# A change to a kernel

A Trainium2 kernel in raw Bass. Each change is traced through the code before it is run; then its result is given, and at the end why.

## The inputs

From the reference program:

~~~python
D_MODEL = 1024
BATCH = 1
SEQ = 512
DEPTH = 2
CHUNK = 64
RMS_EPS = 1e-6
S5_WIDTH = 512
S5_GROUP_CH = 16
S5_GROUPS = S5_WIDTH // S5_GROUP_CH
S5_STATE = 64
ML_HEADS = 4
ML_HEAD_DIM = 128
ML_WIDTH = ML_HEADS * ML_HEAD_DIM
ML_CONV = 4
AB_IN = S5_WIDTH + 3 * ML_WIDTH
AB_OUT = S5_WIDTH + ML_WIDTH
SWA_Q_HEADS = 16
SWA_KV_HEADS = 2
SWA_GROUP = SWA_Q_HEADS // SWA_KV_HEADS
SWA_HEAD_DIM = 64
SWA_WINDOW = 128
SWA_WIN_CHUNKS = SWA_WINDOW // CHUNK
SWA_QKV = (SWA_Q_HEADS + 2 * SWA_KV_HEADS) * SWA_HEAD_DIM
N_REL_BUCKETS = 32
REL_MAX_DIST = 128
D_FF = 2816
FFN_CONV = 3
N_EVEN = (DEPTH + 1) // 2
N_ODD = DEPTH // 2
kernel_name = 'hybrid_s5_mlstm_swa_convffn'
~~~

The reference program's inputs, by name, type and shape:

~~~text
x: float32 [1, 512, 1024]
rel_bias: float32 [32, 16]
norm_mix_g: float32 [2, 1024]
norm_ffn_g: float32 [2, 1024]
norm_final_g: float32 [1024]
ffn_w_up: float32 [2, 1024, 5632]
ffn_conv_w: float32 [2, 3, 2816]
ffn_conv_b: float32 [2, 2816]
ffn_w_down: float32 [2, 2816, 1024]
ab_w_in: float32 [1, 1024, 2048]
s5_log_dt: float32 [1, 32]
s5_a_re: float32 [1, 32, 64]
s5_a_im: float32 [1, 32, 64]
s5_b_re: float32 [1, 32, 64, 16]
s5_b_im: float32 [1, 32, 64, 16]
s5_c_re: float32 [1, 32, 16, 64]
s5_c_im: float32 [1, 32, 16, 64]
s5_d: float32 [1, 512]
s5_w_glu: float32 [1, 512, 512]
ml_conv_w: float32 [1, 4, 512]
ml_conv_b: float32 [1, 512]
ml_w_q: float32 [1, 4, 128, 128]
ml_w_k: float32 [1, 4, 128, 128]
ml_w_gates: float32 [1, 1536, 8]
ml_b_gates: float32 [1, 8]
ml_norm_g: float32 [1, 512]
ab_w_out: float32 [1, 1024, 1024]
swa_w_qkv: float32 [1, 1024, 1280]
swa_b_qkv: float32 [1, 1280]
swa_sinks: float32 [1, 16]
swa_w_o: float32 [1, 1024, 1024]
~~~

## The kernel

This version passes the check below. Parts that the changes do not touch are left out, as marked.

~~~python
from contextlib import ExitStack
import numpy as np
import concourse.bass as bass
from concourse import mybir
P = 128
SEQ = 512
DM = 1024
KB = DM // P
D_FF = 2816
FJ = D_FF // P
HEADS = 4
SB = SEQ // P
GROUPS, GCH, STATE = 32, 16, 64
# ... lines 14 to 30 left out
T_UP = [27, 113]
T_DN = [T_UP[0] + 2 * FJ, T_UP[1] + 2 * FJ]
T_QKV = T_DN[0] + 3 * KB
NQKV = 10
# ... lines 35 to 37 left out
O_IN, O_QK, O_O, O_GLU, O_OUT = 0, 12, 16, 20, 24
O_UP = [32, 102]
O_DN = [O_UP[0] + 2 * FJ, O_UP[1] + 2 * FJ]
O_QKV = O_DN[0] + KB
O_WO = O_QKV + NQKV
assert O_WO + KB == O_UP[1]
RAWS, RING = 2, 4
IN_BANK = (0, 1, 2, 3, 4, 5, 6, 0, 1, 2, 3, 0, 1, 2, 3, 0, 1, 2, 3, 0)
COLS = {}
def _col(name, n):
    COLS[name] = (sum(w for _, w in COLS.values()), n)
for _n, _w in (("g_mix0", KB), ("g_ffn0", KB), ("g_mix1", KB), ("g_ffn1", KB), ("g_fin", KB),
               ("fw0", 4 * FJ), ("fw1", 4 * FJ), ("mlw", 4 * HEADS), ("mlb", HEADS), ("mlg", HEADS),
               ("bqkv", NQKV), ("sink", QH // 2), ("bgate", 1), ("ddiag", GROUPS),
               ("ldt", PAIRS), ("are", PAIRS), ("aim", PAIRS), ("wg", 12 * 8), ("selg", 8)):
    _col(_n, _w)
NCOL = sum(w for _, w in COLS.values())
OUT_TILES = [T_YA, T_YA, T_YA + 1, T_YA + 1] + [T_OUT + k for k in range(4)]
OUT_SPLITS = [None, T_YA + RING, None, T_YA + 1 + RING] + [T_OUT + k + RING for k in range(4)]
WO_TILES = [T_WO + m for m in range(KB)]
WO_SPLITS = [T_WO + m + RING for m in range(KB)]
ITEMS = 2 * KB
# ... lines 60 to 67 stand in the diff
    def __init__(self, sem):
        self.sem, self.n, self.i, self.per = sem, 0, None, 0
    def up(self, ins):
        ins.then_inc(self.sem, 1)
# ... lines 72 to 74 left out
    def enter(self, i, per):
        self.i, self.per, self.base = i, per, self.n
    def leave(self, iters):
        assert self.n - self.base == self.per, (self.n - self.base, self.per)
        self.i, self.n = None, self.base + self.per * iters
def build(nc, wstream, xT, params, bc, consts, band, outT, u_scratch):
# ... lines 81 to 83 left out
    def sem(name):
        return ctx.enter_context(nc.semaphore(name))
    top = [nc.sbuf_base + (-nc.sbuf_base) % 64]
    def at(name, shape, offset, dt=f32):
        return nc.alloc_sbuf_tensor_at(name, shape, dt, offset=offset)
# ... lines 89 to 94 left out
    raw = sb("raw", [P, RAWS, 8 * P])
    whi = sb("whi", [P, RING, 8 * P], f32r)
    wlo = sb("wlo", [P, RING, 8 * P], f32r)
    xn_at = top[0]
    xhi = sb("xhi", [P, KB, SEQ], f32r)
    xlo = sb("xlo", [P, KB, SEQ], f32r)
# ... lines 101 to 103 left out
    mean_w = sb("mean_w", [P, P])
    rstd = sb("rstd", [P, SEQ])
    sq = sb("sq", [P, 2, SEQ])
    ssum_at = top[0]
    ssum = sb("ssum", [P, SEQ])
    warm = sb("warm", [P, 1])
    prm = sb("prm", [P, NCOL + 1])
    def col(name, j=0, parts=P):
        o = COLS[name][0] + j
        return prm[0:parts, o:o + 1]
    def cols(name, parts=P):
        o, n = COLS[name]
        return prm[0:parts, o:o + n]
    base = top[0]
# ... lines 118 to 127 left out
    ahi, alo, gpad, cbuf, sbuf, vbuf, abuf = plan(
# ... lines 129 to 146 left out
    xin = at("xin", [P, KB, SEQ], m1_at)
# ... lines 148 to 163 left out
    ebuf = at("ebuf", [P, SB, SEQ], xn_at + 8 * 2048)
    nmrow = at("nmrow", [HEADS, 2, SEQ], ssum_at - 4096)
    qk2, aj2 = plan(("qk2", [P, 2 * PAIRS, SUP], f32), ("aj2", [P, 2 * PAIRS, SUP], f32), start=ssum_at)
    tail = sigo_at + 8192 + size([P, 2, PAIRS, NCH + 1]) + 2048
    bcp, xpad, cacc, xcf, ptmp, sm, qq, acol = plan(
        ("bcp", [P, 4, PAIRS * GCH], f32), ("xpad", [P, 3 + SEQ], f32), ("cacc", [P, SEQ], f32),
        ("xcf", [P, SEQ], f32), ("ptmp", [P, 4, 256], f32), ("sm", [P, 40, PAIRS], f32),
        ("qq", [P, 2, SUP, PAIRS], f32), ("acol", [P, SB, HEADS], f32), start=tail)
    pt_at = tail + 4096 + 2112 + 2 * 2048
    rtmp = at("rtmp", [P, 2, 2, PAIRS, GCH], tail + 4096 + 2112)
    lf = at("lf", [HEADS, SEQ], tail + 4096)
    st1 = at("st1", [P, 2 * PAIRS, SUP], pt_at)
    st2 = at("st2", [P, 2 * PAIRS, SUP], pt_at + 1024)
    fre, fim = ff[:, 0, :, :], ff[:, 1, :, :]
    gre, gim = gg[:, 0, :, :], gg[:, 1, :, :]
    (aq, akd, avT, vwin, bandsb, sbuf2, pbuf, ptb, ohi, olo, st) = plan(
        ("aq", [P, 8, SEQ], f32), ("akd", [P, 2, WIN + SEQ], f32), ("avT", [P, WIN + SEQ], f32),
        ("vwin", [P, NC, P], f32), ("bandsb", [P, 8, P], f32), ("sbuf2", [P, 2, 4, KW], f32),
# ... lines 182 to 195 stand in the diff
    mean_done, rstd_done, rms_done = sem("mean_done"), sem("rstd_done"), sem("rms_done")
    xhi_done, xlo_done = sem("xhi_done"), sem("xlo_done")
    dve_step, act_step, pool_step = sem("dve_step"), sem("act_step"), sem("pool_step")
    conv_done, silu_done, a_done, ahi_done, alo_done = (sem(n) for n in (
        "conv_done", "silu_done", "a_done", "ahi_done", "alo_done"))
# ... lines 201 to 206 left out
    dt_done, g_built, lam_sq = sem("dt_done"), sem("g_built"), sem("lam_sq")
# ... lines 208 to 227 left out
    kt_copied, kt_ready = sem("kt_copied"), sem("kt_ready")
    kdup_in = sem("kdup_in")
    qkv_done, vwin_ready, vwin_copied = sem("qkv_done"), sem("vwin_ready"), sem("vwin_copied")
    asc_ready, asc_read, asc_done, aexp_done, anorm_done, apt_ready, apt_copied, ao_ready = (sem(n) for n in (
# ... lines 232 to 239 stand in the diff
            eng.wait_ge(tile_used, t[1] * t[2] + used_count(t[0]))
        elif t == T_QK:
            eng.wait_ge(qk_ready, 8)
        elif t in (T_GLU, T_GLU + 1):
            eng.wait_ge(glu_ready, 2 * (t - T_GLU + 1))
        else:
            eng.wait_ge(tile_used, used_count(t))
# ... lines 247 to 257 stand in the diff
            sp.dma_start(raw[:, s, :], wstream[t]).then_inc(raw_in[s], 16)
        def loads(t0, t1):
            with sp.Fori(t0 // 2, t1 // 2) as r:
                need0, need1 = sp.snap(r * 2 - 1), sp.snap(r * 2)
                sp.wait_ge(lo_done, need0)
# ... lines 263 to 269 stand in the diff
        sp.wait_ge(out_freed, 4)
        sp.dma_start(u_scratch.rearrange("m p s c -> p m (s c)"), uperm[:, :, :]).then_inc(u_saved, 16)
        load(9, 1, 8)
        sp.wait_ge(u_saved, 16)
        for s in range(CH):
            src = u_scratch.rearrange("m (g i) s c -> i (m g) s c", i=GCH)[:, :, CH - 1 - s, :]
            sp.dma_start(uc[s * GCH:(s + 1) * GCH, :, :], src).then_inc(u_back, 16)
        for t in range(10, 20):
            load(t, t % RAWS, t - 1)
        sp.wait_ge(k_final, 1)
        sp.wait_ge(toep_clear, 1)
        for t in range(CH):
            sp.dma_start(toep[(CH - 1 - t) * GCH:P, t, :, :],
# ... lines 283 to 285 left out
        sp.wait_ge(yb_done, HEADS)
        sp.wait_ge(galo_done, 4)
        sp.dma_start(h[:, :, :], xT).then_inc(x_back, 16)
        load(22, 0, 21)
        load(T_OUT, 1, T_OUT - 1)
        loads(T_OUT + 1, T_QKV + 5)
        sp.wait_ge(tile_used, used_count(T_DN[0] + 3 * KB - 1))
        sp.dma_start(bandsb[:, :, :], band).then_inc(band_in, 16)
        loads(T_QKV + 5, T_QKV + 7)
        sp.wait_ge(qkv_done, 1)
        sp.dma_start(akd[AHD:P, 0, WIN:], akd[0:AHD, 0, WIN:]).then_inc(kdup_in, 16)
# ... lines 297 to 309 stand in the diff
        G = nc.gpsimd
        def do(ins):
            steps.up(ins)
        def settle():
            pool.wait_ge(pool_step, steps.value())
        G.memset(ones[:, :], 1.0)
        G.memset(prm[:, NCOL:NCOL + 1], EPS)
        G.memset(mean_w[:, :], 1.0 / DM).then_inc(consts_set, 1)
        G.memset(xpad[:, 0:3], 0.0)
        G.memset(xs[:, :, :, 0:1], 0.0).then_inc(pads_set, 1)
# ... lines 320 to 322 left out
        def add_square(n, m):
            pool.wait_ge(sq_done, n + 1)
            if m == 0:
                pool.wait_ge(mean_done, n // KB)
                G.tensor_copy(ssum[:, :], sq[:, m % 2, :]).then_inc(acc_done, 1)
            else:
                pool.wait_ge(acc_done, n)
                G.tensor_tensor(ssum[:, :], ssum[:, :], sq[:, m % 2, :], ALU.add).then_inc(acc_done, 1)
        pool.wait_ge(params_in, 16)
# ... lines 332 to 362 left out
        G.tensor_tensor(den, Tt[:, 0, :], Tt[:, 1, :], ALU.add).then_inc(lam_sq, 1)
        pool.wait_ge(dt_done, 1)
# ... lines 365 to 404 left out
        def g_step(s, src, br, bi, last=None):
# ... lines 406 to 410 left out
            steps.up(ins) if last is None else ins.then_inc(last, 1)
# ... lines 412 to 434 left out
        G.tensor_scalar(neg, neg, -1.0, None, ALU.mult).then_inc(g_built, 1)
        pool.wait_ge(mean_done, 1)
# ... lines 437 to 447 left out
        G.tensor_scalar(i2[:, 0, :, :], i2[:, 1, :, :], -1.0, None, ALU.mult).then_inc(prep_done, 1)
# ... lines 449 to 478 left out
        G.memset(xs[:, 0, :, 0:1], 0.0).then_inc(scan_done, 1)
        sum_squares(1)
        sum_squares(2)
        for w in range(2 * NC):
            p4 = pbuf[:, w % 4, :, 0:KW - 1]
            pool.wait_ge(asum_inv, w + 1)
            G.tensor_tensor(p4, p4, st[:, w % 4, 2, :].unsqueeze(2).to_broadcast([P, 4, P]),
                            ALU.mult).then_inc(anorm_done, 1)
# ... lines 487 to 496 stand in the diff
        A = nc.scalar.activation
        def split_hi(t, i=0, per=0):
            act.wait_ge(raw_in[t % RAWS], i * (8 * per) + 16 * (t // RAWS + 1))
            if t >= RING:
                wait_tile_used(act, (t - RING, i, per) if per else t - RING)
            A(whi[:, t % RING, :], raw[:, t % RAWS, :], ACT.Copy).then_inc(hi_done, 1)
        def square(src, n, slot, i=0, per=0):
# ... lines 504 to 524 stand in the diff
        root_mean_square(0)
        for t in range(1, 12):
            if 4 <= t < 8:
                m = t - 4
                split_hi(t + RING)
# ... lines 530 to 534 left out
                A(xchi[:, m, :], xcf[:, :], ACT.Copy).then_inc(xchi_done, 1)
            else:
                split_hi(t + RING)
        for b in range(8):
            act.wait_ge(m1_ready, b + 1)
            dst = (m1re if b < 4 else m1im)[:, 4 * (b % 4):4 * (b % 4) + 4, :]
            A(dst, bank[4 + b % 4][:, :].rearrange("p (j q) -> p j q", q=P), ACT.Copy).then_inc(m1_copied, 1)
        act.wait_ge(s5in_ready, 2)
        for hd in range(HEADS):
            act.wait_ge(qk_ready, HEADS + hd + 1)
            A(kT[:, hd, :], bank[IN_BANK[O_QK + hd]][:, :], ACT.Copy).then_inc(k_evac, 1)
# ... lines 546 to 552 left out
        for hd in range(HEADS):
            act.wait_ge(vtok_ready, hd + 1)
            A(vtok[:, hd, :, :], bank[5 + hd % 3][:, :].rearrange("p (s v) -> p s v", v=P),
              ACT.Copy).then_inc(vtok_copied, 1)
# ... lines 557 to 560 left out
        A(lf[:, :], lf[:, :], ACT.Exp, scale=-1.0).then_inc(expf_done, 1)
        act.wait_ge(expf_done, 1)
        A(lf[:, :], lf[:, :], ACT.Ln, bias=1.0).then_inc(lnf_done, 1)
        split_hi(T_O + 1 + RING)
        act.wait_ge(k_ready, 1)
        A(kt[:, :], bank[7][:, :], ACT.Copy).then_inc(kt_copied, 1)
        act.wait_ge(sum_rows, 1)
        A(nmrow[:, 1, :], nmrow[:, 1, :], ACT.Exp, scale=-2.0).then_inc(emrow_done, 1)
        split_hi(T_O + 2 + RING)
        for m in range(4):
            if m == 3:
                split_hi(T_O + 3 + RING)
            act.wait_ge(out_freed, O_O + m + 1)
            A(sigo[:, m, :], sigo[:, m, :], ACT.Sigmoid).then_inc(sigo_done, 1)
        act.preload_act_table_set("natural_log_exp_and_others")
        def decay(hd, s):
# ... lines 577 to 579 left out
            A(ebuf[:, s, P * s:], bank[2][:, P * s:], ACT.Exp, bias=acol[:, s, hd:hd + 1]).then_inc(e_done, 1)
        def head_squares(hd):
# ... lines 582 to 584 left out
            A(hsq[:, :], bank[NUM_BANK[hd]][:, :], ACT.Square).then_inc(hsq_done, 1)
            if hd >= 2:
                act.wait_ge(yb_done, hd - 1)
            A(dsq[:, hd % 2, :], bank[NUM_BANK[hd] + 1][:, :], ACT.Square, scale=DEN_SCALE ** 0.5).then_inc(dsq_done, 1)
        def head_factor(hd):
# ... lines 590 to 592 left out
            A(dsq[:, hd % 2, :], dsq[:, hd % 2, :], ACT.Exp, scale=-0.5).then_inc(hfac_done, 1)
        def head_hi(hd):
            act.wait_ge(o_scaled, hd + 1)
            A(xhi[:, 4 + hd, :], hb[:, hd % 2, :], ACT.Copy).then_inc(ybhi_done, 1)
        def s5_output(q):
            act.wait_ge(y_ready, q + 1)
            A(ysb[:, q // 2, :, 4 * (q % 2):4 * (q % 2) + 4, :].rearrange("p t j i -> p j t i"),
              bank[q % 2][:, :].rearrange("p (j t i) -> p j t i", t=CH, i=GCH), ACT.Copy).then_inc(y_copied, 1)
        def s5_gelu(half):
# ... lines 602 to 607 left out
            for m in (2 * half, 2 * half + 1):
                A(xhi[:, m, :], ga[:, m, :], ACT.Copy).then_inc(gahi_done, 1)
# ... lines 610 to 633 left out
        def gated_hi(m):
            act.wait_ge(out_freed, O_GLU + m + 1)
            A(xhi[:, m, :], yaf[:, m, :], ACT.Copy).then_inc(yahi_done, 1)
# ... lines 637 to 645 left out
        def residual_squares(splits, o0, n, g):
            for m in range(KB):
                if m < KB - 1 and splits[m]:
                    split_hi(splits[m])
                if m == KB - 1 and n == 1:
                    for b in range(KB - 1):
                        act.wait_ge(x_free, b + 1)
                        A(xhi[:, b, :], h[:, b, :], ACT.Copy, scale=col(g, b)).then_inc(xhi_done, 1)
                act.wait_ge(out_freed, o0 + m + 1)
                if m == KB - 1 or n == 3:
                    A(xhi[:, m, :], h[:, m, :], ACT.Copy, scale=col(g, m)).then_inc(xhi_done, 1)
                square(h[:, m, :], KB * n + m, m % 2)
            split_hi(splits[-1])
        def mlp(l):
            t0, d0 = T_UP[l], T_DN[l]
            with act.Fori(0, FJ // 2) as i:
                for jj in range(2):
                    j = FJ * l + jj
                    split_hi(t0 + 2 * jj + RING, i, 4)
                    split_hi(t0 + 2 * jj + 1 + RING, i, 4)
                    act.wait_ge(conv_done, i * 2 + (j + 1))
                    A(sbuf[:, :], cbuf[:, :], ACT.Silu).then_inc(silu_done, 1)
                    act.wait_ge(a_done, i * 2 + (j + 1))
                    A(ahi[:, i * 2 + jj, :], abuf[:, :], ACT.Copy).then_inc(ahi_done, 1)
            n = 1 + 2 * l + 1
            def down(i, last):
# ... lines 672 to 682 stand in the diff
                            o = COLS["g_mix1"][0] + m
                            A(xhi[:, i * 4 + m, :], h[:, i * 4 + m, :], ACT.Copy,
                              scale=prm[:, bass.ds(i * 4 + o, 1)]).then_inc(xhi_done, 1)
            if l == 0:
                with act.Fori(0, 2) as i:
                    down(i, False)
            else:
                down(0, False)
                down(1, True)
        residual_squares(OUT_SPLITS, O_OUT, 1, "g_ffn0")
        root_mean_square(1)
        mlp(0)
        root_mean_square(2)
# ... lines 696 to 703 left out
        def item_probs(v):
# ... lines 705 to 707 left out
            A(ptb[:, v % 2, :], bank[6][:, :], ACT.Copy).then_inc(apt_copied, 1)
        def item_hi(v):
            act.wait_ge(ao_ready, v + 1)
            A(ohi[:, v // 2, 256 * (v % 2):256 * (v % 2) + 256], bank[7][:, 0:256], ACT.Copy).then_inc(ohi_done, 1)
        for m in range(3):
            split_hi(T_QKV + m + RING)
            if m == 1:
                for b in range(2):
                    act.wait_ge(vwin_ready, b + 1)
                    A(vwin[:, 4 * b:4 * b + 4, :], bank[4 + b][:, :].rearrange("p (c v) -> p c v", v=P),
                      ACT.Copy).then_inc(vwin_copied, 1)
        for s in range(ITEMS + 3):
# ... lines 720 to 723 left out
            if s < ITEMS:
                item_exp(s)
            if s % 2 and s < 14:
                split_hi(T_QKV + 3 + s // 2 + RING)
# ... lines 728 to 734 stand in the diff
        V = nc.vector
        def settle():
            dve.wait_ge(dve_step, steps.value())
        def split_lo(t, i=0, per=0):
            dve.wait_ge(hi_done, i * per + (t + 1))
            V.tensor_tensor(wlo[:, t % RING, :], raw[:, t % RAWS, :], whi[:, t % RING, :].bitcast(f32),
                            ALU.subtract).then_inc(lo_done, 1)
        def operand_lo(src, g, k, m):
            dve.wait_ge(xhi_done, KB * k + m + 1)
            V.scalar_tensor_tensor(out=xlo[:, m, :], in0=src[:, m, :], scalar=col(g, m),
                                   in1=xhi[:, m, :].bitcast(f32), op0=ALU.mult,
                                   op1=ALU.subtract).then_inc(xlo_done, 1)
        def row_factor(n):
# ... lines 748 to 762 stand in the diff
                dve.wait_ge(acc_done, m)
                V.tensor_tensor(ssum[:, :], ssum[:, :], sq[:, m % 2, :], ALU.add).then_inc(acc_done, 1)
            else:
                V.tensor_copy(ssum[:, :], sq[:, 0, :]).then_inc(acc_done, 1)
        wait_tile_used(dve, 0)
        split_lo(RING)
        dve.wait_ge(lam_sq, 1)
        V.reciprocal(sm[:, 9, :], sm[:, 9, :]).then_inc(s5_recip, 1)
        row_factor(0)
# ... lines 772 to 775 left out
        def g_step(s):
# ... lines 777 to 779 left out
            part = slice(s * GCH, (s + 1) * GCH)
            steps.up(V.tensor_tensor(gg[:, 0, :, part], gtmp[:, 0, 0], gtmp[:, 1, 1], ALU.subtract))
            V.tensor_tensor(gg[:, 1, :, part], gtmp[:, 0, 1], gtmp[:, 1, 0], ALU.add).then_inc(g_mid, 1)
# ... lines 783 to 785 left out
        def read_out(s):
# ... lines 787 to 789 left out
            part = slice(s * GCH, (s + 1) * GCH)
            steps.up(V.tensor_tensor(ff[:, 0, :, part], rtmp[:, 0, 0], rtmp[:, 1, 1], ALU.add))
            V.tensor_tensor(ff[:, 1, :, part], rtmp[:, 0, 1], rtmp[:, 1, 0], ALU.subtract).then_inc(f_done, 1)
            settle()
            dve.wait_ge(f_done, s + 1)
        for t in range(12):
# ... lines 796 to 802 left out
            if t < 4:
                V.tensor_tensor(uperm[:, m, :].rearrange("p (s c) -> p c s", s=CH),
                                src[:, :].rearrange("p (c s) -> p c s", s=CH),
                                rstd[:, :].rearrange("p (c s) -> p c s", s=CH), ALU.mult).then_inc(out_freed, 1)
            elif t < 8:
                V.tensor_tensor(xpad[:, 3:], src[:, :], rstd[:, :], ALU.mult).then_inc(out_freed, 1)
                dve.wait_ge(out_freed, t + 1)
# ... lines 810 to 822 left out
                V.tensor_tensor(xclo[:, m, :], xcf[:, :], xchi[:, m, :].bitcast(f32),
                                ALU.subtract).then_inc(xclo_done, 1)
            else:
                if m == 0:
                    dve.wait_ge(u_saved, 16)
                V.tensor_tensor(vT[:, m, :], src[:, :], rstd[:, :], ALU.mult).then_inc(out_freed, 1)
# ... lines 829 to 834 left out
        for hd in range(HEADS):
            dve.wait_ge(qk_ready, hd + 1)
            dve.wait_ge(s5in_ready, 2) if hd == 0 else None
            V.tensor_copy(qT[:, hd, :], bank[IN_BANK[O_QK + hd]][:, :]).then_inc(out_freed, 1)
# ... lines 839 to 848 left out
        def out_gate(m):
            wait_tile_used(dve, T_O + m)
            V.tensor_tensor(sigo[:, m, :], bank[IN_BANK[O_O + m]][:, :], rstd[:, :], ALU.mult).then_inc(out_freed, 1)
# ... lines 852 to 854 left out
        V.tensor_scalar(g8[:, :], bank[4][0:104, :], col("bgate", 0, 104), None, ALU.add).then_inc(gates_copied, 1)
# ... lines 856 to 858 left out
        steps.up(V.scalar_tensor_tensor(out=lf[:, :], in0=bank[5][0:HEADS, :], scalar=0.0, in1=lf[:, :],
                                        op0=ALU.min, op1=ALU.subtract))
# ... lines 861 to 869 left out
        V.tensor_tensor(nmrow[:, 1, :], lf[:, :], fcum[:, :], ALU.add).then_inc(sum_rows, 1)
# ... lines 871 to 879 left out
        V.tensor_tensor(ksb[0:GCH, :, :], ksb[0:GCH, :, :], skip, ALU.add).then_inc(k_final, 1)
# ... lines 881 to 906 left out
        def head_sum(hd):
            dve.wait_ge(hms_ready, hd + 1)
            dve.wait_ge(floor_done, hd + 1)
            V.tensor_tensor(dsq[:, hd % 2, :], dsq[:, hd % 2, :], bank[3][:, :], ALU.add).then_inc(hms_added, 1)
# ... lines 911 to 914 left out
        def head_lo(hd):
            dve.wait_ge(ybhi_done, hd + 1)
            V.tensor_tensor(xlo[:, 4 + hd, :], hb[:, hd % 2, :], xhi[:, 4 + hd, :].bitcast(f32),
                            ALU.subtract).then_inc(yb_done, 1)
# ... lines 919 to 941 left out
        for m in range(4):
            dve.wait_ge(gahi_done, m + 1)
            V.tensor_tensor(xlo[:, m, :], ga[:, m, :], xhi[:, m, :].bitcast(f32),
                            ALU.subtract).then_inc(galo_done, 1)
        def gated_lo(m):
            dve.wait_ge(yahi_done, m + 1)
            V.tensor_tensor(xlo[:, m, :], yaf[:, m, :], xhi[:, m, :].bitcast(f32),
                            ALU.subtract).then_inc(ya_done, 1)
        def gated(m):
            dve.wait_ge(glusig_done, m + 1)
            V.tensor_tensor(yaf[:, m, :].rearrange("p (c s) -> p c s", s=CH),
                            ga[:, m, :].rearrange("p (s c) -> p c s", s=CH),
                            gsig[:, m, :].rearrange("p (s c) -> p c s", s=CH), ALU.mult).then_inc(out_freed, 1)
# ... lines 955 to 966 left out
        def residual(tiles, splits, o0, g, n):
            for m in range(KB):
                if m == KB - 1 and n == 1:
                    dve.wait_ge(out_freed, o0 + KB - 1)
# ... lines 971 to 975 left out
                V.tensor_tensor(h[:, m, :], h[:, m, :], bank[(o0 + m) % 4][:, :], ALU.add).then_inc(out_freed, 1)
                if m and n == 3:
                    dve.wait_ge(out_freed, o0 + m)
                    operand_lo(h, g, n, m - 1)
            dve.wait_ge(out_freed, o0 + KB)
# ... lines 981 to 983 left out
        def mlp(l):
            t0, d0, fw = T_UP[l], T_DN[l], "fw%d" % l
            V.memset(gpad[:, 0:2], 0.0)
            with dve.Fori(0, FJ // 2) as i:
                steps.enter(i, 4)
                for jj in range(2):
# ... lines 990 to 995 left out
                    V.tensor_tensor(gpad[:, 2:], bank[(O_UP[l] + 2 * jj) % 4][:, :], rstd[:, :],
                                    ALU.mult).then_inc(out_freed, 1)
                    dve.wait_ge(out_freed, i * 4 + (O_UP[l] + 2 * jj + 1))
                    if j:
                        dve.wait_ge(silu_done, i * 2 + j)
                    steps.up(V.tensor_scalar(cbuf[:, :], gpad[:, 2:], tap(2), tap(3), ALU.mult, ALU.add))
                    settle()
                    steps.up(V.scalar_tensor_tensor(out=cbuf[:, :], in0=gpad[:, 1:1 + SEQ], scalar=tap(1),
                                                    in1=cbuf[:, :], op0=ALU.mult, op1=ALU.add))
                    settle()
                    V.scalar_tensor_tensor(out=cbuf[:, :], in0=gpad[:, 0:SEQ], scalar=tap(0),
                                           in1=cbuf[:, :], op0=ALU.mult, op1=ALU.add).then_inc(conv_done, 1)
                    wait_tile_used(dve, (t0 + 2 * jj + 1, i, 4))
                    split_lo(t0 + 2 * jj + 1 + RING, i, 4)
                    V.tensor_tensor(vbuf[:, :], bank[(O_UP[l] + 2 * jj + 1) % 4][:, :], rstd[:, :],
                                    ALU.mult).then_inc(out_freed, 1)
                    dve.wait_ge(out_freed, i * 4 + (O_UP[l] + 2 * jj + 2))
                    dve.wait_ge(silu_done, i * 2 + (j + 1))
                    V.tensor_tensor(abuf[:, :], vbuf[:, :], sbuf[:, :], ALU.mult).then_inc(a_done, 1)
                    dve.wait_ge(ahi_done, i * 2 + (j + 1))
                    V.tensor_tensor(alo[:, i * 2 + jj, :], abuf[:, :], ahi[:, i * 2 + jj, :].bitcast(f32),
# ... lines 1017 to 1027 stand in the diff
                        if l == 0:
                            o = COLS["g_mix1"][0] + m
                            dve.wait_ge(out_freed, i * 4 + (O_DN[0] + m + 1))
                            dve.wait_ge(xhi_done, i * 4 + (2 * KB + m + 1))
                            V.scalar_tensor_tensor(
                                out=xlo[:, i * 4 + m, :], in0=h[:, i * 4 + m, :],
                                scalar=prm[:, bass.ds(i * 4 + o, 1)], in1=xhi[:, i * 4 + m, :].bitcast(f32),
                                op0=ALU.mult, op1=ALU.subtract).then_inc(xlo_done, 1)
            if l == 0:
                with dve.Fori(0, 2) as i:
                    down(i, False)
# ... lines 1039 to 1045 stand in the diff
        row_factor(2)
        V.memset(akd[:, :, 0:WIN], 0.0)
        steps.up(V.memset(avT[:, 0:WIN], 0.0))
        def qkv_tile(m):
            wait_tile_used(dve, T_QKV + m)
            src = bank[(O_QKV + m) % 4]
            if m == 0:
                for f in range(2):
                    r = slice(AHD * f, AHD * f + AHD)
                    ins = V.tensor_tensor(akd[r, f, WIN:], src[r, :], rstd[r, :], ALU.mult)
                    if f == 0:
                        steps.up(ins)
                ins.then_inc(out_freed, 1)
                settle()
                dve.wait_ge(out_freed, O_QKV + 1)
                for f in range(2):
                    r = slice(AHD * f, AHD * f + AHD)
                    ins = V.tensor_scalar(akd[r, f, WIN:], akd[r, f, WIN:], col("bqkv")[r, :], None, ALU.add)
# ... lines 1064 to 1066 left out
            V.tensor_tensor(dst, src[:, :], rstd[:, :], ALU.mult).then_inc(out_freed, 1)
            dve.wait_ge(out_freed, O_QKV + m + 1)
            V.tensor_scalar(dst, dst, col("bqkv", m), None, ALU.add).then_inc(qkv_done, 1)
        def scores(w):
            pair, part = w // 2, w % 2
# ... lines 1072 to 1077 left out
            V.scalar_tensor_tensor(
                out=s4, in0=bank[4 + w % 2][:, :].rearrange("p (j k) -> p j k", k=P), scalar=float(AHD) ** -0.5,
                in1=bandsb[:, pair:pair + 1, :].to_broadcast([P, 4, P]), op0=ALU.mult,
                op1=ALU.add).then_inc(asc_read, 1)
# ... lines 1082 to 1091 left out
        def item_lo(v):
            part = slice(256 * (v % 2), 256 * (v % 2) + 256)
            dve.wait_ge(ohi_done, v + 1)
            V.tensor_tensor(olo[:, v // 2, part], bank[7][:, 0:256], ohi[:, v // 2, part].bitcast(f32),
                            ALU.subtract).then_inc(olo_done, 1)
        for m in range(3):
            qkv_tile(m)
            split_lo(T_QKV + m + RING)
        dve.wait_ge(band_in, 16)
        for s in range(ITEMS + 4):
# ... lines 1102 to 1105 left out
            if s == 14:
                split_lo(T_WO + 3)
            if s < ITEMS:
                scores(s)
            if s % 2 and s < 14:
                qkv_tile(3 + s // 2)
            if s and s % 2 == 0 and s < 14:
# ... lines 1113 to 1122 stand in the diff
        def block3(dst, slot, b, rhi, rlo, start, stop):
            wh, wl = whi[:, slot, b * P:(b + 1) * P], wlo[:, slot, b * P:(b + 1) * P]
            MM(dst, wh, rhi, start=start, stop=False)
            MM(dst, wh, rlo, start=False, stop=False)
            return MM(dst, wl, rhi, start=False, stop=stop)
        def product(t, o, i=0, per=0, fresh=None, frees=False):
            pe.wait_ge(lo_done, i * per + (t + 1))
            if o >= 4:
                pe.wait_ge(out_freed, i * per + (o - 3))
            for b in range(KB):
                if fresh is not None:
                    pe.wait_ge(fresh[0], fresh[1] + b + 1)
                ins = block3(bank[o % 4][:, :], t % RING, b, xhi[:, b, :], xlo[:, b, :], b == 0, b == KB - 1)
                if frees and b < KB - 1:
                    ins.then_inc(x_free, 1)
            ins.then_inc(tile_used, 1)
        def mean(n):
            pe.wait_ge(acc_done, KB * (n + 1))
            MM(bank[7][:, :], mean_w[:, :], ssum[:, :], start=True, stop=True).then_inc(mean_done, 1)
        def transpose(dst, src, k):
            return nc.tensor.transpose(dst, src, ident[0:k, 0:k])
        pe.wait_ge(consts_set, 1)
# ... lines 1145 to 1153 stand in the diff
            ins.then_inc(tile_used, 1)
            if t == 2:
                mean(0)
        def project(t, o):
            pe.wait_ge(lo_done, t + 1)
            need = max([k + 1 for k in range(o) if IN_BANK[k] == IN_BANK[o]] + [0])
            if need:
                pe.wait_ge(out_freed, need)
            for b in range(KB):
                ins = block3(bank[IN_BANK[o]][:, :], t % RING, b, xhi[:, b, :], xlo[:, b, :],
                             b == 0, b == KB - 1)
            ins.then_inc(tile_used, 1)
# ... lines 1166 to 1168 left out
        pe.wait_ge(out_freed, 7)
        pe.wait_ge(rms_done, 1)
# ... lines 1171 to 1187 left out
        pe.wait_ge(lo_done, T_QK + 1)
        pe.wait_ge(xclo_done, HEADS)
        for b in range(8):
            o = O_QK + b % 4
            if b < 4:
                pe.wait_ge(out_freed, max(k + 1 for k in range(o) if IN_BANK[k] == IN_BANK[o]))
            else:
                pe.wait_ge(out_freed, o + 1)
# ... lines 1196 to 1237 left out
        def broadcast_row(hd, row):
# ... lines 1239 to 1243 left out
            MM(bank[2 + row][:, :], pick, nmrow[:, row, :], start=True, stop=True).then_inc(
# ... lines 1245 to 1251 left out
        def mean_square(hd):
            pe.wait_ge(hsq_done, hd + 1)
            pe.wait_ge(floor_done, hd + 1)
            MM(bank[3][:, :], mean_w[:, :], hsq[:, :], start=True, stop=True).then_inc(hms_ready, 1)
# ... lines 1256 to 1278 left out
        pe.wait_ge(out_freed, O_GLU)
# ... lines 1280 to 1285 left out
        for hd in range(HEADS):
            for s in range(SB):
# ... lines 1288 to 1295 left out
                MM(bank[NUM_BANK[hd] + 1][:, P * s:], ones[:, :], w, start=s == 0, stop=s == SB - 1).then_inc(w_used, 1)
# ... lines 1297 to 1317 left out
        pe.wait_ge(lo_done, T_GLU + 2)
# ... lines 1319 to 1327 left out
        pe.wait_ge(lo_done, T_YB + 2)
        for b in range(4, KB):
            pe.wait_ge(yb_done, b - 3)
            for m in range(4):
                ins = block3(bank[m][:, :], (T_YB + m // 2) % RING, 4 * (m % 2) + b - 4, xhi[:, b, :],
                             xlo[:, b, :], b == 4, False)
                if b == KB - 1 and m % 2:
                    ins.then_inc(tile_used, 1)
        for m in range(4):
            t = T_YA + m // 2
            pe.wait_ge(lo_done, t + 1)
            for b in range(4):
                if m == 0:
                    pe.wait_ge(ya_done, b + 1)
                ins = block3(bank[m][:, :], t % RING, 4 * (m % 2) + b, xhi[:, b, :], xlo[:, b, :], False, b == 3)
            if m % 2:
                ins.then_inc(tile_used, 1)
        for m in range(4):
            product(T_OUT + m, O_OUT + 4 + m, frees=m == 3)
        def mlp(l):
            for s in range(4):
                product(T_UP[l] + s, O_UP[l] + s, fresh=(xlo_done, KB * (1 + 2 * l)) if s == 0 else None)
                if s == 0:
                    mean(1 + 2 * l)
# ... lines 1352 to 1370 stand in the diff
            if m == 0:
                mean(2)
        pe.wait_ge(qkv_done, 2)
        for b in range(2):
# ... lines 1375 to 1378 left out
        def item_scores(w):
            pair, part = w // 2, w % 2
# ... lines 1381 to 1400 left out
        def item_out(v):
            pair, part = v // 2, v % 2
# ... lines 1403 to 1405 left out
            else:
                pe.wait_ge(rms_done, 3)
# ... lines 1408 to 1414 left out
        def wo_block(m, b):
            t, o = T_WO + m, O_WO + m
            if b == 0:
                pe.wait_ge(lo_done, t + 1)
                pe.wait_ge(out_freed, o - 3)
            pe.wait_ge(olo_done, 2 * b + 2)
            return block3(bank[o % 4][:, :], t % RING, b, ohi[:, b, :], olo[:, b, :], b == 0, b == KB - 1)
        for s in range(ITEMS + 3):
            if s < 14:
                m = 3 + s // 2
                t, o = T_QKV + m, O_QKV + m
                if s % 2 == 0:
                    pe.wait_ge(lo_done, t + 1)
                    pe.wait_ge(out_freed, o - 3)
                for b in range(4 * (s % 2), 4 * (s % 2) + 4):
                    ins = block3(bank[o % 4][:, :], t % RING, b, xhi[:, b, :], xlo[:, b, :], b == 0, b == KB - 1)
                if s % 2:
                    ins.then_inc(tile_used, 1)
# ... lines 1433 to 1441 left out
        for b in range(6, KB):
            for m in range(4):
                ins = wo_block(m, b)
                if b == KB - 1:
                    ins.then_inc(tile_used, 1)
        for m in range(4, KB):
            for b in range(KB):
# ... lines 1449 to 1458 stand in the diff
    return w.reshape(k, P, P).transpose(1, 0, 2).reshape(P, k * P)
def _tiles(w):
    return [_tile(w[:, c:c + P]) for c in range(0, w.shape[1], P)]
def _columns(v):
# ... lines 1463 to 1469 left out
def kernel(**inputs):
# ... lines 1471 to 1487 left out
    def mlp(l):
# ... lines 1489 to 1492 left out
        for w in _tiles(a["ffn_w_down"][l]):
            for k0, k1 in ((0, 8), (8, 15), (15, FJ)):
                part = w[:, k0 * P:k1 * P]
# ... lines 1496 to 1506 left out
    wstream = np.ascontiguousarray(np.stack(stream))
# ... lines 1508 to 1510 left out
    prm = np.zeros((P, NCOL), f32)
# ... lines 1512 to 1541 left out
    xT = a["x"][0].T.reshape(KB, P, SEQ).transpose(1, 0, 2)
# ... lines 1543 to 1547 left out
    outT = nc.dram_tensor("outT", (P, KB, SEQ), dt, kind="ExternalOutput").ap()
# ... lines 1549 to 1553 left out
~~~

## The check

Each version is built for the chip and then run in the instruction-level simulator with its race detector on. The run must end, and the outputs must be finite and agree with the reference within bounds. A version can fail by a data race, a semaphore race, a deadlock, NaN or inf, wrong values, a read of memory that it has not written, or a refusal by the build. The simulator fills memory that was never written with NaN and refuses most reads of bytes that still belong to an earlier tile.

## Change 1, to the kernel above

~~~diff
--- before.py
+++ after.py
@@ -60,8 +60,6 @@
 WO_FIRST = {14: ((0, 0), (1, 0), (2, 0), (0, 1), (1, 1)), 15: ((2, 1), (3, 0), (3, 1), (0, 2), (1, 2)),
             16: ((2, 2), (3, 2), (0, 3), (1, 3), (2, 3)), 17: ((3, 3), (0, 4), (1, 4), (2, 4), (3, 4)),
             18: ((0, 5), (1, 5), (2, 5), (3, 5))}
-POOL_OUT = 2
-STORES = [2, 3, 0, 4, 5, 1, 6, 7]
 def used_count(t):
     return t + 1 if t < T_QK else t if t < T_GLU else t - 2
 class Steps:
@@ -182,14 +180,16 @@
         ("pbuf", [P, 4, 4, KW], f32), ("ptb", [P, 2, SEQ], f32), ("ohi", [P, 8, SEQ], f32r),
         ("olo", [P, 8, SEQ], f32r), ("st", [P, 4, 3, 4], f32))
     assert base + 5 * 16384 + 4096 <= h_at
-    outb = at("outb", [P, KB, SEQ], base)
+    outb = at("outb", [P, KB, SEQ], xn_at)
     bank = [ctx.enter_context(nc.psum_tensor(f"bank{b}", [P, SEQ], f32)) for b in range(8)]
     raw_in = [sem(f"raw_in{s}") for s in range(RAWS)]
+    half_in = [sem(f"half_in{t}") for t in range(RING)]
+    gain_in, half_hi, half_lo = sem("gain_in"), sem("half_hi"), sem("half_lo")
     hi_done, lo_done = sem("hi_done"), sem("lo_done")
     tile_used = sem("tile_used")
     out_freed = sem("out_freed")
     params_in, con_in, bc_in, band_in = sem("params_in"), sem("con_in"), sem("bc_in"), sem("band_in")
-    x_in = [sem(f"x_in{k}") for k in range(4)]
+    x_in = [sem(f"x_in{k}") for k in range(KB)]
     consts_set = sem("consts_set")
     pads_set = sem("pads_set")
     sq_done, acc_done = sem("sq_done"), sem("acc_done")
@@ -232,8 +232,11 @@
         "asc_ready", "asc_read", "asc_done", "aexp_done", "anorm_done", "apt_ready", "apt_copied", "ao_ready"))
     asum_inv = sem("asum_inv")
     out_done, out_saved = sem("out_done"), sem("out_saved")
+    half_ready, half_added, half_squared, half_mean, half_log, half_factor = (sem(n) for n in (
+        "half_ready", "half_added", "half_squared", "half_mean", "half_log", "half_factor"))
+    HALF = [slice(0, SEQ // 2), slice(SEQ // 2, SEQ)]
     x_free = sem("x_free")
-    hg_done, pool_out = sem("hg_done"), sem("pool_out")
+    last_bank = (bank[(O_DN[1] + KB - 1) % 4], bank[4])
     block = ctx.enter_context(nc.Block())
     def wait_tile_used(eng, t):
         if isinstance(t, tuple):
@@ -247,11 +250,24 @@
     @block.sync
     def _(sp):
         pairs_of = wstream[0:T_END - 1].rearrange("(r s) p f -> r s p f", s=RAWS)
-        sp.dma_start(prm[:, 0:NCOL], params).then_inc(params_in, 16)
-        for k in range(4):
-            sp.dma_start(xin[:, 2 * k:2 * k + 2, :], xT[:, 2 * k:2 * k + 2, :]).then_inc(x_in[k], 16)
-            if k in (0, 1):
-                sp.dma_start(raw[:, k, :], wstream[k]).then_inc(raw_in[k], 16)
+        sp.dma_start(prm[:, 0:KB], params[:, 0:KB]).then_inc(gain_in, 16)
+        for k in range(KB):
+            sp.dma_start(xin[:, k, :], xT[:, k, :]).then_inc(x_in[k], 16)
+            if k < 4:
+                part = slice(512 * (k % 2), 512 * (k % 2) + 512)
+                sp.dma_start(raw[:, k // 2, part], wstream[k // 2][:, part]).then_inc(
+                    raw_in[k // 2] if k % 2 else half_in[k // 2], 16)
+            if k == 0:
+                sp.dma_start(prm[:, KB:NCOL], params[:, KB:NCOL]).then_inc(params_in, 16)
+        for t in (2, 3):
+            for k in range(2):
+                part = slice(512 * k, 512 * k + 512)
+                if k:
+                    sp.wait_ge(lo_done, t - 1)
+                else:
+                    sp.wait_ge(half_lo, t - 1)
+                sp.dma_start(raw[:, t % RAWS, part], wstream[t][:, part]).then_inc(
+                    raw_in[t % RAWS] if k else half_in[t], 16)
         sp.dma_start(con[:, :, :], consts).then_inc(con_in, 16)
         def load(t, s, need):
             sp.wait_ge(lo_done, need)
@@ -263,7 +279,6 @@
                 sp.dma_start(raw[:, 0, :], pairs_of[r, 0]).then_inc(raw_in[0], 16)
                 sp.wait_ge(lo_done, need1)
                 sp.dma_start(raw[:, 1, :], pairs_of[r, 1]).then_inc(raw_in[1], 16)
-        loads(2, 4)
         sp.dma_start(bcp[:, :, :], bc).then_inc(bc_in, 16)
         for t in range(4, 9):
             load(t, t % RAWS, t - 1)
@@ -297,13 +312,11 @@
         sp.dma_start(akd[0:AHD, 1, WIN:], akd[AHD:P, 1, WIN:]).then_inc(kdup_in, 16)
         loads(T_QKV + 7, T_END - 1)
         load(T_END - 1, 0, T_END - 2)
-        for m in STORES:
-            if m < POOL_OUT:
-                sp.wait_ge(pool_out, m + 1)
-            else:
-                sp.wait_ge(out_done, m - POOL_OUT + 1)
-            sp.dma_start(outT[:, m, :], outb[:, m, :]).then_inc(out_saved, 16)
-        sp.wait_ge(out_saved, 16 * KB)
+        for k in range(8):
+            part, ms = HALF[k // 4], slice(2 * (k % 4), 2 * (k % 4) + 2)
+            sp.wait_ge(out_done, 2 * k + 2)
+            sp.dma_start(outT[:, ms, part], outb[:, ms, part]).then_inc(out_saved, 16)
+        sp.wait_ge(out_saved, 16 * 8)
     @block.gpsimd
     def _(pool):
         steps = Steps(pool_step)
@@ -487,10 +500,6 @@
         sum_squares(3)
         for m in range(KB - 1):
             add_square(KB * 4 + m, m)
-        pool.wait_ge(hg_done, POOL_OUT)
-        pool.wait_ge(rstd_done, 5)
-        for m in range(POOL_OUT):
-            G.tensor_tensor(outb[:, m, :], h[:, m, :], rstd[:, :], ALU.mult).then_inc(pool_out, 1)
     @block.scalar
     def _(act):
         steps = Steps(act_step)
@@ -504,21 +513,37 @@
             if n >= 2:
                 act.wait_ge(acc_done, i * per + n - 1)
             A(sq[:, slot, :], src, ACT.Square).then_inc(sq_done, 1)
+        def last_factor():
+            act.wait_ge(out_freed, O_DN[1])
+            for hf in range(2):
+                act.wait_ge(half_added, hf + 1)
+                if hf == 0:
+                    act.wait_ge(acc_done, 5 * KB - 2)
+                A(sq[:, (KB - 1) % 2, HALF[hf]], h[:, KB - 1, HALF[hf]], ACT.Square).then_inc(half_squared, 1)
+                if hf == 0:
+                    act.preload_act_table_set("natural_log_exp_and_others")
+                act.wait_ge(half_mean, hf + 1)
+                A(rstd[:, HALF[hf]], bank[7][:, HALF[hf]], ACT.Ln, bias=prm[:, NCOL:NCOL + 1]).then_inc(half_log, 1)
+                act.wait_ge(half_log, hf + 1)
+                A(rstd[:, HALF[hf]], rstd[:, HALF[hf]], ACT.Exp, scale=-0.5).then_inc(half_factor, 1)
         def root_mean_square(n):
             A(warm[:, :], prm[:, NCOL:NCOL + 1], ACT.Sqrt)
             act.wait_ge(mean_done, n + 1)
             if n:
-                act.wait_ge(out_freed, (0, O_GLU, O_DN[0], O_WO, O_DN[1])[n])
+                act.wait_ge(out_freed, (0, O_GLU, O_DN[0], O_WO)[n])
             A(rstd[:, :], bank[7][:, :], ACT.Sqrt, bias=prm[:, NCOL:NCOL + 1]).then_inc(rms_done, 1)
         act.wait_ge(consts_set, 1)
         A(warm[:, :], prm[:, NCOL:NCOL + 1], ACT.Exp)
-        act.wait_ge(params_in, 16)
-        A(sm[:, 39, :], cols("ldt"), ACT.Exp).then_inc(dt_done, 1)
-        for t in range(RING):
-            act.wait_ge(x_in[t], 16)
-            for m in (2 * t, 2 * t + 1):
-                A(xhi[:, m, :], xin[:, m, :], ACT.Copy, scale=col("g_mix0", m)).then_inc(xhi_done, 1)
-            split_hi(t)
+        act.wait_ge(gain_in, 16)
+        for k in range(KB):
+            act.wait_ge(x_in[k], 16)
+            A(xhi[:, k, :], xin[:, k, :], ACT.Copy, scale=col("g_mix0", k)).then_inc(xhi_done, 1)
+            t, part = k // 2, slice(512 * (k % 2), 512 * (k % 2) + 512)
+            act.wait_ge(raw_in[t % RAWS] if k % 2 else half_in[t], 16 * (t // RAWS + 1) if k % 2 else 16)
+            A(whi[:, t, part], raw[:, t % RAWS, part], ACT.Copy).then_inc(hi_done if k % 2 else half_hi, 1)
+            if k == 0:
+                act.wait_ge(params_in, 16)
+                A(sm[:, 39, :], cols("ldt"), ACT.Exp).then_inc(dt_done, 1)
         for m in range(KB):
             square(xin[:, m, :], m, m % 2)
         split_hi(RING)
@@ -672,11 +697,8 @@
                 for s in range(12):
                     if not (last and s >= 8):
                         split_hi(d0 + s + RING, i, 12)
-                    if s % 3 == 2:
+                    if s % 3 == 2 and not (last and s == 11):
                         m = s // 3
-                        if last and s == 11:
-                            for k in range(POOL_OUT):
-                                A(h[:, k, :], h[:, k, :], ACT.Copy, scale=col("g_fin", k)).then_inc(hg_done, 1)
                         act.wait_ge(out_freed, i * 4 + (O_DN[l] + m + 1))
                         square(h[:, i * 4 + s // 3, :], KB * n + s // 3, (s // 3) % 2, i, 4)
                         if l == 0:
@@ -728,7 +750,7 @@
         residual_squares(WO_SPLITS, O_WO, 3, "g_ffn1")
         root_mean_square(3)
         mlp(1)
-        root_mean_square(4)
+        last_factor()
     @block.vector
     def _(dve):
         steps = Steps(dve_step)
@@ -748,15 +770,18 @@
             dve.wait_ge(rms_done, n + 1)
             V.reciprocal(rstd[:, :], rstd[:, :]).then_inc(rstd_done, 1)
             dve.wait_ge(rstd_done, n + 1)
+        dve.wait_ge(gain_in, 16)
+        for k in range(KB):
+            dve.wait_ge(x_in[k], 16)
+            dve.wait_ge(xhi_done, k + 1)
+            V.scalar_tensor_tensor(out=xlo[:, k, :], in0=xin[:, k, :], scalar=col("g_mix0", k),
+                                   in1=xhi[:, k, :].bitcast(f32), op0=ALU.mult,
+                                   op1=ALU.subtract).then_inc(xlo_done, 1)
+            t, part = k // 2, slice(512 * (k % 2), 512 * (k % 2) + 512)
+            dve.wait_ge(hi_done if k % 2 else half_hi, t + 1)
+            V.tensor_tensor(wlo[:, t, part], raw[:, t % RAWS, part], whi[:, t, part].bitcast(f32),
+                            ALU.subtract).then_inc(lo_done if k % 2 else half_lo, 1)
         dve.wait_ge(params_in, 16)
-        for t in range(RING):
-            dve.wait_ge(x_in[t], 16)
-            for m in (2 * t, 2 * t + 1):
-                dve.wait_ge(xhi_done, m + 1)
-                V.scalar_tensor_tensor(out=xlo[:, m, :], in0=xin[:, m, :], scalar=col("g_mix0", m),
-                                       in1=xhi[:, m, :].bitcast(f32), op0=ALU.mult,
-                                       op1=ALU.subtract).then_inc(xlo_done, 1)
-            split_lo(t)
         for m in range(KB):
             dve.wait_ge(sq_done, m + 1)
             if m:
@@ -1017,11 +1042,11 @@
                                     ALU.subtract).then_inc(alo_done, 1)
             steps.leave(FJ // 2)
             def down(i, last):
-                for s in range(12):
+                for s in range(8 if last else 12):
                     wait_tile_used(dve, (d0 + s, i, 12))
                     if not (last and s >= 8):
                         split_lo(d0 + s + RING, i, 12)
-                    if s % 3 == 2:
+                    if s % 3 == 2 and not (last and s == 11):
                         m = s // 3
                         V.tensor_tensor(h[:, i * 4 + m, :], h[:, i * 4 + m, :], bank[(O_DN[l] + m) % 4][:, :],
                                         ALU.add).then_inc(out_freed, 1)
@@ -1039,7 +1064,10 @@
             else:
                 down(0, False)
                 down(1, True)
-            dve.wait_ge(out_freed, O_DN[l] + KB)
+                wait_tile_used(dve, T_DN[1] + 3 * 6 + 2)
+                V.tensor_tensor(h[:, KB - 2, :], h[:, KB - 2, :], bank[(O_DN[1] + 6) % 4][:, :],
+                                ALU.add).then_inc(out_freed, 1)
+            dve.wait_ge(out_freed, O_DN[l] + KB - l)
         dve.wait_ge(x_back, 16)
         residual(OUT_TILES, OUT_SPLITS, O_OUT, "g_ffn0", 1)
         mlp(0)
@@ -1113,10 +1141,22 @@
                 split_lo(T_QKV + 2 + s // 2 + RING)
         residual(WO_TILES, WO_SPLITS, O_WO, "g_ffn1", 3)
         mlp(1)
-        row_factor(4)
-        for m in range(POOL_OUT, KB):
-            V.scalar_tensor_tensor(out=outb[:, m, :], in0=h[:, m, :], scalar=col("g_fin", m), in1=rstd[:, :],
-                                   op0=ALU.mult, op1=ALU.mult).then_inc(out_done, 1)
+        def add_half(hf):
+            dve.wait_ge(half_ready, hf + 1)
+            V.tensor_tensor(h[:, KB - 1, HALF[hf]], h[:, KB - 1, HALF[hf]], last_bank[hf][:, HALF[hf]],
+                            ALU.add).then_inc(half_added, 1)
+        def scale_half(hf, ms):
+            dve.wait_ge(half_factor, hf + 1)
+            for m in ms:
+                V.scalar_tensor_tensor(out=outb[:, m, HALF[hf]], in0=h[:, m, HALF[hf]], scalar=col("g_fin", m),
+                                       in1=rstd[:, HALF[hf]], op0=ALU.mult, op1=ALU.mult).then_inc(out_done, 1)
+        add_half(0)
+        dve.wait_ge(half_added, 1)
+        scale_half(0, range(0, 4))
+        add_half(1)
+        scale_half(0, range(4, KB))
+        dve.wait_ge(half_added, 2)
+        scale_half(1, range(0, KB))
     @block.tensor
     def _(pe):
         MM = nc.tensor.matmul
@@ -1145,9 +1185,9 @@
         for _ in range(12):
             MM(bank[6][:, 0:P], ones[:, :], ones[:, :], start=True, stop=True)
         for t in range(RING):
-            pe.wait_ge(lo_done, t + 1)
             for b in (2 * t, 2 * t + 1):
                 pe.wait_ge(xlo_done, b + 1)
+                pe.wait_ge(lo_done if b % 2 else half_lo, t + 1)
                 for m in range(4):
                     ins = block3(bank[m][:, :], t, 4 * (b % 2) + m, xhi[:, b, :], xlo[:, b, :],
                                  b == 0, b == KB - 1)
@@ -1352,19 +1392,46 @@
             with pe.Fori(1, FJ // 2) as i:
                 for s in range(4):
                     product(T_UP[l] + s, O_UP[l] + s, i, 4)
-            with pe.Fori(0, 2) as i:
-                for m in range(4):
-                    pe.wait_ge(out_freed, i * 4 + (O_DN[l] + m - 3))
-                    for part in range(3):
-                        t = T_DN[l] + 3 * m + part
-                        pe.wait_ge(lo_done, i * 12 + (t + 1))
-                        ks = (range(0, 8), range(8, 15), range(15, FJ))[part]
-                        for k in ks:
-                            if k == 0 or k == FJ - 2:
-                                pe.wait_ge(alo_done, FJ * (l + 1) - (2 if k == 0 else 0))
-                            ins = block3(bank[(O_DN[l] + m) % 4][:, :], t % RING, k - ks[0], ahi[:, k, :],
-                                         alo[:, k, :], k == 0, k == FJ - 1)
-                        ins.then_inc(tile_used, 1)
+            parts = (range(0, 8), range(8, 15), range(15, FJ))
+            def down(i, m):
+                pe.wait_ge(out_freed, i * 4 + (O_DN[l] + m - 3))
+                for part, ks in enumerate(parts):
+                    t = T_DN[l] + 3 * m + part
+                    pe.wait_ge(lo_done, i * 12 + (t + 1))
+                    for k in ks:
+                        if k == 0 or k == FJ - 2:
+                            pe.wait_ge(alo_done, FJ * (l + 1) - (2 if k == 0 else 0))
+                        ins = block3(bank[(O_DN[l] + m) % 4][:, :], t % RING, k - ks[0], ahi[:, k, :],
+                                     alo[:, k, :], k == 0, k == FJ - 1)
+                    ins.then_inc(tile_used, 1)
+            if l == 0:
+                with pe.Fori(0, 2) as i:
+                    for m in range(4):
+                        down(i, m)
+                return
+            for m in range(KB - 1):
+                down(m // 4, m % 4)
+            pe.wait_ge(out_freed, O_DN[1] + KB - 4)
+            for hf in range(2):
+                for part, ks in enumerate(parts):
+                    t = T_DN[1] + 3 * (KB - 1) + part
+                    if hf == 0:
+                        pe.wait_ge(lo_done, t + 1)
+                    for k in ks:
+                        ins = block3(last_bank[hf][:, HALF[hf]], t % RING, k - ks[0], ahi[:, k, HALF[hf]],
+                                     alo[:, k, HALF[hf]], k == 0, k == FJ - 1)
+                    if hf == 1 and part == 0:
+                        last_mean(0)
+                ins.then_inc(half_ready, 1)
+            last_mean(1)
+        def last_mean(hf):
+            if hf == 0:
+                pe.wait_ge(acc_done, KB * 5 - 1)
+                pe.wait_ge(rms_done, 4)
+            MM(bank[7][:, HALF[hf]], mean_w[:, :], ssum[:, HALF[hf]], start=True, stop=False)
+            pe.wait_ge(half_squared, hf + 1)
+            MM(bank[7][:, HALF[hf]], mean_w[:, :], sq[:, (KB - 1) % 2, HALF[hf]], start=False,
+               stop=True).then_inc(half_mean, 1)
         mlp(0)
         for m in range(3):
             product(T_QKV + m, O_QKV + m, fresh=(xlo_done, 2 * KB) if m == 0 else None)
@@ -1449,10 +1516,6 @@
                 ins = wo_block(m, b)
             ins.then_inc(tile_used, 1)
         mlp(1)
-        pe.wait_ge(acc_done, KB * 5 - 1)
-        MM(bank[7][:, :], mean_w[:, :], ssum[:, :], start=True, stop=False)
-        pe.wait_ge(sq_done, KB * 5)
-        MM(bank[7][:, :], mean_w[:, :], sq[:, (KB - 1) % 2, :], start=False, stop=True).then_inc(mean_done, 1)
     ctx.close()
 def _tile(w):
     k = w.shape[0] // P
~~~

### Trace

1. Hunks in order.
- `POOL_OUT` and `STORES` go.
- `outb` moves from `base` to `xn_at`. New semaphores are `half_in[4]`, `gain_in`, `half_hi`, `half_lo` and eight `x_in`.
- Six `half_*` semaphores, `HALF` and `last_bank` come; `hg_done` and `pool_out` go.
- SP start: params, xin and tiles 0 to 3 load in pieces. SP end: eight half-row stores.
- Pool loses its two output rows.
- ACT: `last_factor` replaces `root_mean_square(4)`; the start loop is per k.
- DVE: start loop per k, shorter last `down`, `add_half`, `scale_half`.
- PE: first tiles gated per half, down loop split, `last_mean` on bank 7.

2. Start, SP side. For k=0..3 the pieces are tile 0 part 0 (`half_in[0]`), tile 0 part 1 (`raw_in[0]`=16), tile 1 part 0 (`half_in[1]`), tile 1 part 1 (`raw_in[1]`=16). For t=2, part 0 waits `half_lo`>=1 and part 1 waits `lo_done`>=1; for t=3 both waits are 2. Could tile 2 overwrite raw slot 0 too early? `half_lo`=1 comes from the DVE subtraction that reads raw part 0, and that waited for `half_hi`=1, the ACT read. The second half has the same chain through `hi_done`. `raw_in[0]` reaches 32 only after tile 2, and its first 16 had to arrive before `lo_done`=1, so no two transfers share a wait. `split_hi(4)` needs 48, from `load(4,0,3)`. The counts match.

3. Does the later `con` transfer close a cycle? It now stands behind `lo_done`>=2. That count needs `gain_in`, `x_in[0..3]`, the first pieces and `params_in`, all issued before SP's first wait, plus `consts_set` from Pool's opening memsets. No link asks for `con_in`.

4. Start, ACT, DVE and PE. `g_mix0` has column offset 0 and width 8, so `params[:, 0:KB]` covers `col("g_mix0", k)`. The `ldt` exponent waits for `params_in`, and DVE waits for it right after the loop. At k=7 ACT has t=3, part 512:1024, `raw_in[1]`>=32, giving `hi_done`=4. DVE ends at `half_lo`=4, `lo_done`=4, `xlo_done`=8. PE at b=2 reads blocks 0..3 of slot 1, which is part 0, after `half_lo`>=2. At b=3 it reads blocks 4..7 after `lo_done`>=2. Each block sits in the half its wait covers.

5. Last down projection, counts. T_DN[1]=157 and O_DN[1]=146. DVE `down(1, True)` runs s=0..7: its last split is tile 157+12+7+4=180, and it adds h[4], h[5]. It then waits for tile 177 and adds h[6] from bank 152%4=0, so `out_freed`=153; the following wait is 146+8-1=153. ACT still runs s=8 and waits for 4+146+2+1=153, which is met. PE at m=6 waits for 149, the count for index 148 in the same bank. The last block waits for 150, and index 149 was in bank 153%4=1. Tiles 178, 179, 180 lie in slots 2, 3, 0, and nothing refills them for the second pass.

6. `last_bank` is bank 1 and bank 4. Half 0 goes to bank 1, read by `add_half(0)` while PE writes bank 4. Bank 4 was last read by attention scores on DVE; PE has since waited on many later DVE increments. `half_ready` sits on the final matmul of each half and reaches 1 and 2. There is no overlap of banks here.

7. Squares and sum. Pool adds m=0..6, so `acc_done` ends at 39, the value `last_mean(0)` waits for. ACT overwrites sq slot 1 after `acc_done`>=38, the add of m=5 that read that slot. The wait for `rms_done`>=4 matches the four remaining calls. `mean_w` times `ssum` plus `mean_w` times the last square gives the same mean. Exp of -0.5 Ln gives the reciprocal root, with the EPS column as bias; ACT waits `half_log` between them.

8. Is rstd overwritten under a reader? ACT waits for `out_freed`>=146, after all 44 up evacuations that multiply by rstd. DVE scaling waits for `half_factor`, and ACT then writes only the other half.

9. Deadlock at the end? DVE adds half 0, then waits for `half_factor` 1. ACT needs `half_added` 1 and `half_mean` 1; PE needs `half_squared` 1 and no second-half event. DVE then adds half 1 and releases ACT and PE. The chain moves forward.

10. Bank 7. `last_mean(0)` finishes columns 0:256; ACT reads them with Ln after `half_mean`>=1. `last_mean(1)` issues its start matmul on columns 256:512 before `pe.wait_ge(half_squared, 2)`. What orders ACT's Ln on the first half before that matmul? The second-half loop takes no `lo_done` wait, and only the second matmul is behind `half_squared` 2. So this pair shares a bank without a semaphore edge. The Trainium skill, PSUM page, says a collision needs both engines on the bank and quadrant at the same time, disjoint columns included. Between them PE has parts 1 and 2: 14 blocks of three 256-column matmuls, 42 in all, at over 100 ns each, more than 4 µs. The Ln starts as soon as `half_mean` is 1 and lasts about half a microsecond. The bytes are disjoint, and the accesses are far apart in time. Clearing the bank's bits does no harm, as the first group has stopped. It remains the one weak place.

11. `outb` covers exactly the 16384 bytes of `xhi`. PE's last `xhi` reads are the up products; DVE later waited for tile 177. Moving off `base` keeps it clear of the operands PE still reads. Stores k=0..7 wait for 2..16 of 16 increments, in the order DVE writes: half 0 rows 0..7, then half 1. All of `outT` is covered, and `out_saved` reaches 128.

12. Forecast. Counts, slots and values close throughout. The riskiest access is the start matmul of `last_mean(1)` in bank 7 against the first Ln: disjoint bytes and 42 matmuls of distance speak for it, while a check by bank and semaphore order alone would report a data race. A pass is slightly more likely.

Verdict before the run: it passes the check (chance of passing: 60 in 100).

### Result

The version failed with a data race.

~~~text
PsumBankConflict: PSUM bank conflict (core 0): PE WRITE(bank7) and the earlier Activation READ(bank7) both use PSUM bank 7, partitions 0-31, and nothing orders them: the earlier instruction is Activation instruction #547 and engine PE is only synchronized with Activation instructions through #546.
Prior Instruction I-1872 : ACT Activation wait:S[half_mean]>=1 out=[dt.float32@rstd_57_set:[[512, 128], [1, 256]]] in=[dt.float32@bank7_set:[[512, 128], [1, 256]], dt.float32@prm_61_set+443:[[444, 128], [1, 1]], 1, 0] func=ActivationFunctionType.Ln  update:S[half_log]++1
Current Instruction I-6929 :  PE Matmult out=[dt.float32@bank7_set+256:[[512, 128], [1, 256]]] in=[dt.float32@ssum_59_set+256:[[512, 128], [1, 256]], dt.float32@mean_w_56_set:[[128, 128], [1, 128]]] start_tensor_calc=True stop_tensor_calc=False tile_size=(128, 128) tile_position=(0, 0) 
~~~

## Trying a fix

Step 10 found this fault. I-1872 is the first-half `Ln` on bank 7, Activation instruction #547; I-6929 is the start matmul of `last_mean(1)`, and PE is synchronized only through #546. PE must wait for `half_log` 1, the `Ln`'s own increment, before that matmul.

~~~diff
--- before.py
+++ after.py
@@ -1429,4 +1429,6 @@
                 pe.wait_ge(acc_done, KB * 5 - 1)
                 pe.wait_ge(rms_done, 4)
+            else:
+                pe.wait_ge(half_log, 1)
             MM(bank[7][:, HALF[hf]], mean_w[:, :], ssum[:, HALF[hf]], start=True, stop=False)
             pe.wait_ge(half_squared, hf + 1)
~~~

`half_log` reaches 1 when the first `Ln` has finished reading bank 7, so I-6929 is ordered after it. The `Ln` needs only `half_mean` 1, which PE has already signalled, so no cycle arises. The second `half_log` increment follows `half_mean` 2 and thus this wait, so the count is safe. The other bank reuses and the output counts close on paper; a fault hidden behind the first one is the remaining risk. Chance of passing: 88 in 100.

The patched version passed the check.

The run confirms that no race, deadlock or wrong value shows once PE waits for `half_log` 1; the patched version was not run on a chip. The patch cures the fault: the start matmul now follows the first `Ln`'s read on every run. It gives up only the freedom of that matmul to start while the `Ln` still reads; both halves stay in bank 7, and the rest of the change is kept.

## Why change 1 failed

The rule goes by bank and quadrant: the message states it, and the Trainium skill's PSUM page says to guard by bank × quadrant, not by address. Before the change the last mean was one full-width group on bank 7, read by one `Sqrt`, and nothing wrote the bank after that read.

On a chip the skill says a collision corrupts reads or writes only when both accesses coincide. Here 42 matmuls of 256 columns, over 4 µs warm by the skill's rate, usually separate them, but nothing guarantees it. Harm is possible, not shown; not run on a chip.

The trace in hindsight. Step 10 found the exact pair and wrote that it "shares a bank without a semaphore edge", then let it go because "the accesses are far apart in time". It assumed that elapsed time counts as order. The stated check runs a race detector and fails a version for a data race, so the missing edge decided the case before the run. Step 12 named this outcome and still forecast a pass.

The printed code showed the gap: in the failing version the `start=True` matmul stands above `pe.wait_ge(half_squared, hf + 1)`, and the second-half loop waits on nothing after the waits of `last_mean(0)`, the newest of which on ACT is `half_squared` 1.

Step 6 is right about bank 4: PE "has since waited on many later DVE increments". One of them, which it does not name, is `out_freed` 150 before the half loop. Step 8 is sound: it rests the rstd overwrite on `out_freed` 146, which does cover the 44 up evacuations. The counts in steps 2, 4 and 5 hold.

To carry over. When a PSUM result is split into column halves that stay in one bank, check that the second half's first matmul, not only a later one, waits for the other engine's read of the first half. Disjoint columns and a long gap in time are not an order.
